# A change to a kernel

A Trainium2 kernel in Tile for eight cores. Each change is traced through the code before it is run; then its result is given, and at the end why.

## The inputs

From the reference program:

~~~python
D_MODEL = 2048
BATCH = 1
SEQ = 256
DEPTH = 1
N_META = 16
Q_BLOCK = 128
HEAD_DIM = 128
FOX_HEADS = 6
FOX_W = FOX_HEADS * HEAD_DIM
DIFF_HEADS = 4
DIFF_QK = 64
DIFF_V = 128
DIFF_W = DIFF_HEADS * DIFF_V
CONV_CH = 768
CONV_WIDTH = 31
MIX_W = FOX_W + DIFF_W + CONV_CH
D_FF = 5632
FFN_CONV = 3
EPS = 1e-6
SUBLN_EPS = 1e-5
FOX_SCALE = HEAD_DIM ** -0.5
DIFF_SCALE = DIFF_QK ** -0.5
O_FQ = 0
O_FK = O_FQ + FOX_W
O_FV = O_FK + FOX_W
O_FF = O_FV + FOX_W
O_DQ = O_FF + FOX_HEADS
O_DK = O_DQ + DIFF_HEADS * 2 * DIFF_QK
O_DV = O_DK + DIFF_HEADS * 2 * DIFF_QK
O_CG = O_DV + DIFF_W
N_IN = O_CG + 2 * CONV_CH
kernel_name = "hymba_fox_conformer_diffattn_block"
_drawn_inputs = setup_float32
def setup_float32(seed: int = 0) -> dict:
    key = jax.random.key(0)
    ks = jax.random.split(key, 24)
    f32 = jnp.float32
    def nrm(k, shape, scale):
        return jax.random.normal(k, shape, f32) * scale
    def gain(k, shape):
        return 1.0 + 0.05 * jax.random.normal(k, shape, f32)
    return {
        "x": nrm(ks[0], (BATCH, SEQ, D_MODEL), 1.0),
        "meta_tokens": nrm(ks[1], (N_META, D_MODEL), 1.0),
        "w_in": nrm(ks[2], (DEPTH, D_MODEL, N_IN), D_MODEL ** -0.5),
        "b_f": nrm(ks[3], (DEPTH, FOX_HEADS), 0.1),
        "lam_q1": nrm(ks[4], (DEPTH, DIFF_QK), 0.1),
        "lam_k1": nrm(ks[5], (DEPTH, DIFF_QK), 0.1),
        "lam_q2": nrm(ks[6], (DEPTH, DIFF_QK), 0.1),
        "lam_k2": nrm(ks[7], (DEPTH, DIFF_QK), 0.1),
        "g_sub": gain(ks[8], (DEPTH, DIFF_V)),
        "w_dw": nrm(ks[9], (DEPTH, CONV_WIDTH, CONV_CH), CONV_WIDTH ** -0.5),
        "b_dw": nrm(ks[10], (DEPTH, CONV_CH), 0.02),
        "ln_g": gain(ks[11], (DEPTH, CONV_CH)),
        "ln_b": nrm(ks[12], (DEPTH, CONV_CH), 0.02),
        "w_out": nrm(ks[13], (DEPTH, MIX_W, D_MODEL), MIX_W ** -0.5),
        "w_gate": nrm(ks[14], (DEPTH, D_MODEL, D_FF), D_MODEL ** -0.5),
        "w_up": nrm(ks[15], (DEPTH, D_MODEL, D_FF), D_MODEL ** -0.5),
        "w_ffn_conv": nrm(ks[16], (DEPTH, FFN_CONV, D_FF), FFN_CONV ** -0.5),
        "w_down": nrm(ks[17], (DEPTH, D_FF, D_MODEL), D_FF ** -0.5),
        "g_pre_mix": gain(ks[18], (DEPTH, D_MODEL)),
        "g_post_mix": gain(ks[19], (DEPTH, D_MODEL)),
        "g_pre_ffn": gain(ks[20], (DEPTH, D_MODEL)),
        "g_post_ffn": gain(ks[21], (DEPTH, D_MODEL)),
    }
def setup_float32(seed=0):
    import zlib
    import numpy as np
    out = dict(_drawn_inputs(seed))
    spreads = {}
    factors = {'lam_k1': 3.619, 'lam_q2': 3.831, 'b_dw': 3.338, 'ln_b': 6.34}
    for name, (base, spread) in spreads.items():
        noise = np.random.default_rng([zlib.crc32(name.encode()), seed]).standard_normal(out[name].shape)
        drawn = base * np.exp(spread * noise) if base else spread * noise
        out[name] = __import__('jax').numpy.asarray(drawn.astype(out[name].dtype))
    for name, factor in factors.items():
        out[name] = (out[name] * factor).astype(out[name].dtype)
    return out
def setup_inputs():
    return {k: jnp.asarray(v).astype(jnp.bfloat16) for k, v in setup_float32(0).items()}
~~~

## The kernel

This version passes the check below. Parts that the changes do not touch are left out, as marked.

~~~python
from contextlib import ExitStack
import concourse.bass as bass
import concourse.tile as tile
from concourse import mybir
AX = ("core_a", "core_b", "hbm")
BF = mybir.dt.bfloat16
F32 = mybir.dt.float32
A = mybir.AluOpType
AF = mybir.ActivationFunctionType
XAX = mybir.AxisListType.X
ET = mybir.EngineType
FOX_SCALE = 128.0 ** -0.5
DIFF_SCALE = 0.125
NEG = -1.0e30
LAM_INIT = 0.2
GROUP = [list(range(8))]
def input_shard_spec():
    return {
        "w_out": (None, AX, None),
        "w_gate": (None, None, AX),
        "w_up": (None, None, AX),
        "w_ffn_conv": (None, None, AX),
        "w_down": (None, AX, None),
    }
class InOrder:
    def __init__(self, tc, engine):
        self.tc, self.engine, self.last = tc, engine, None
        self.info = mybir.DependencyInfo(mybir.DependencyClass.NoSync, mybir.DependencyReason.DATA)
    def __getattr__(self, name):
        call = getattr(self.engine, name)
        def issue(*args, **kwargs):
            made = call(*args, **kwargs)
            if self.last is not None:
                self.tc.add_manual_dep(made.ins, self.last.ins.name, self.info, reason="order")
            self.last = made
            return made
        return issue
def kernel(tc, ins, outs):
    nc = tc.nc
    gp = InOrder(tc, nc.gpsimd)
    dv = InOrder(tc, nc.vector)
# ... lines 42 to 49 left out
    dep_order = mybir.DependencyInfo(mybir.DependencyClass.NoSync, mybir.DependencyReason.DATA)
    def after(a, b, info=dep_sync):
        tc.add_manual_dep(a.ins, b.ins.name, info, reason="order")
        return a
    def preload(name, prev):
        p = nc.scalar.preload_act_table_set(name)
        return after(p, prev, dep_order)
    def warm(dst, lhsT, rhs, n, prev):
        for _ in range(n):
            prev = after(nc.tensor.matmul(dst, lhsT=lhsT, rhs=rhs, start=True, stop=True), prev, dep_order)
        return prev
# ... lines 61 to 63 left out
    with tc.sbuf_pool(name="big", bufs=1) as big:
        T = lambda shape, dt, name: big.tile(shape, dt, name=name)
# ... lines 66 to 68 left out
        wo = T([128, 2, 2048], BF, "wo")
        wg = T([128, 16, 704], BF, "wg")
        wu = T([128, 16, 704], BF, "wu")
        wd = T([128, 6, 2048], BF, "wd")
        vt = T([128, 128], BF, "vt")
        vdw = T([62, 128], BF, "vdw")
# ... lines 75 to 80 left out
        gpost = T([128, 256], BF, "gpost")
        ident = T([128, 128], BF, "ident")
        ones = T([128, 128], BF, "ones")
        eps = T([128, 2], F32, "eps")
        onesf = T([128, 128], F32, "onesf")
        Q4 = T([128, 128], F32, "Q4")
        J = T([128, 8, 16], BF, "J")
# ... lines 88 to 90 left out
        xnT = T([128, 16, 272], BF, "xnT")
        vT = T([128, 128], F32, "vT")
        hT = T([128, 16, 33], F32, "hT")
        yT = T([128, 2, 8, 33], BF, "yT")
        comb = T([128, 16, 128], BF, "comb")
        stat = T([1, 2, 258], F32, "stat")
        rstat = T([8, 2, 258], F32, "rstat")
        recv = T([128, 2, 8, 8, 33], BF, "recv")
        send = T([128, 2, 8, 8, 33], BF, "send")
        agS = T([128, 2, 8, 33], BF, "agS")
        every = T([128, 2, 8, 8, 33], BF, "every")
        rsS = T([128, 33], F32, "rsS")
        rsR = T([128, 8, 33], F32, "rsR")
        drecv = T([128, 2, 2048], BF, "drecv")
        fin = T([128, 2, 256], BF, "fin")
        finall = T([128, 2, 8, 256], BF, "finall")
        sm = T([128, 64], F32, "sm")
        prv = T([128, 32], F32, "prv")
        sdum = T([1, 16], F32, "sdum")
        rdum = T([8, 16], F32, "rdum")
        h2r = T([128, 2, 256], F32, "h2r")
        h2p = T([128, 2, 2, 128], BF, "h2p")
        hot = T([128, 512], BF, "hot")[:]
        xa, xb, xm, xo = wd[:, 0, :], wd[:, 1, :], wd[0:16, 2, :], wd[0:33, 3, :]
        if True:
            dma = nc.sync.dma_start
            nc.vector.memset(hot, 0.0)
            with tc.psum_pool(name="hot", bufs=1) as hp:
                hps = hp.tile([128, 512], F32, name="hps")
                for _ in range(8):
# ... lines 121 to 139 left out
            dma(out=w3[:, :, 256:258], in_=wv[:, :, bass.ds(pf, 2)])
            dma(out=bfb[:], in_=ins["b_f"][:, bass.ds(rot * 2, 2)].to_broadcast([128, 2]))
            for i, n in enumerate(("lam_q1", "lam_k1", "lam_q2", "lam_k2")):
                dma(out=vt[55 + i:56 + i, 0:64], in_=ins[n][0:1, :])
            d_w1 = [dma(out=w1[:, 8 * i:8 * i + 8], in_=wv[:, 8 * i:8 * i + 8, bass.ds(p1, 256)]) for i in range(2)]
# ... lines 145 to 153 left out
            def big_dma(**kw):
                d = dma(**kw)
                after(d, chain[-3 if len(chain) > 2 else -2])
                chain.append(d)
            big_dma(out=wo[:, 0], in_=wov[:, 0])
            dma(out=vt[16:32, :], in_=ins["g_post_mix"][0].rearrange("(c p) -> c p", p=128))
            dma(out=vt[32:48, :], in_=ins["g_pre_ffn"][0].rearrange("(c p) -> c p", p=128))
            big_dma(out=wo[:, 1], in_=wov[:, 1])
            for j in range(3):
                dma(out=vt[64 + 5 * j:69 + 5 * j, :], in_=fc[j, 0:640].rearrange("(b p) -> b p", p=128))
            dma(out=vt[79:82, 0:64], in_=fc[:, 640:704])
            big_dma(out=wg[:, 0:2], in_=wgv[:, 0:2])
            dma(out=xo[0:16, :], in_=x[bass.ds(pid * 16, 16), :])
            dma(out=xo[16:32, :], in_=x[bass.ds(pid * 16 + 128, 16), :])
            dma(out=xo[32:33, :], in_=meta[bass.ds(ge1 + 14, 1), :])
            big_dma(out=wg[:, 2:4], in_=wgv[:, 2:4])
            for i in range(2, 6):
                big_dma(out=wg[:, 2 * i:2 * i + 2], in_=wgv[:, 2 * i:2 * i + 2])
            gp.memset(ident[:], 0.0)
            gp.affine_select(out=ident[:], in_=ident[:], pattern=[[-1, 128]], compare_op=A.not_equal, fill=1.0, base=0, channel_multiplier=1)
            gp.memset(ones[:], 1.0)
            gp.memset(onesf[:], 1.0)
            gp.memset(eps[:, 0:1], 1e-6)
# ... lines 177 to 179 left out
            gp.memset(sdum[:], 0.0)
            gp.memset(J[:], 0.0)
            gp.tensor_copy(out=J[0:16], in_=ident[0:16, 0:16].unsqueeze(1).to_broadcast([16, 8, 16]))
            gp.memset(J2[:], 0.0)
            gp.tensor_copy(out=J2[0:16], in_=ident[0:16, 0:16].unsqueeze(2).to_broadcast([16, 16, 8]))
            gp.memset(yT[:, :, 2:8, 32:33], 0.0)
        with tc.collective(replica_groups=GROUP, shared_outs=[rdum[:], rstat[:], recv[:], every[:], rsR[:], drecv[:], finall[:]], sems=13) as cc:
            s_st, s_a0, s_a1, s_ag0, s_ag1, s_rs, s_d0, s_d1, s_d2, s_f0, s_f1, s_x, s_f2 = cc.sems
            typ = ge3 + ge5
            def prep(arm, pps, tags, dg=None, wT=None, hb=None):
                turn = [0]
                def xtile(shape, dt, name):
                    t = tags[turn[0] % len(tags)]
                    turn[0] += 1
                    return pps.tile(shape, dt, name=name, tag=t, bufs=1 if t in ("pt", "x") else 2)
                if True:
                    junk, junk2 = (send[:, i].rearrange("p s c t -> p (s c t)")[:, 0:2048] for i in range(2))
                    vgT, Qm = prv[:, 0:16], prv[:, 16:32]
                    gp.memset(Qm, 1.0)
                    gp.affine_select(out=Qm, in_=Qm, pattern=[[-8, 16]], compare_op=A.is_ge, fill=0.0, base=0, channel_multiplier=1)
                    gp.affine_select(out=Qm, in_=Qm, pattern=[[8, 16]], compare_op=A.is_ge, fill=0.0, base=7, channel_multiplier=-1)
                    pvb = xtile([128, 16], BF, "pvb")
                    pe.transpose(pvb[:], vg[:], ident[:16, :16])
                    dv.tensor_copy(vgT, pvb[:])
                    tiles = ((xa, 128, 16), (xb, 128, 144), (xm, 16, 0))
                    def xtr(i, q, per, eng):
                        xt, n, off = tiles[i]
                        ps = xtile([128, per, n], BF, "xps")
                        for k in range(per):
                            c = q * per + k
                            pe.transpose(ps[:, k, :], xt[:n, 128 * c:128 * c + 128], ident[:n, :n])
                        if eng == "dv":
                            dv.tensor_tensor(out=xnT[:, q * per:(q + 1) * per, off:off + n], in0=ps[:], in1=vgT[:, q * per:(q + 1) * per].unsqueeze(2).to_broadcast([128, per, n]), op=A.mult)
                        else:
                            for k in range(per):
                                c = q * per + k
                                ac.activation(out=xnT[:, c, off:off + n], in_=ps[:, k, :], func=AF.Identity, scale=vgT[:, c:c + 1])
# ... lines 217 to 222 left out
                    def hot(n):
                        for _ in range(n):
                            pe.matmul(hb[:], lhsT=ident[:], rhs=xa[:, 0:512], start=True, stop=True)
# ... lines 226 to 238 left out
                    hot(2)
                    ac.activation(out=junk[:, 0:256], in_=xm2[:], func=AF.Square, accum_out=sm[:, 3:4])
                    ac.activation(out=junk, in_=xa, func=AF.Square, accum_out=sm[:, 0:1])
                    dv.tensor_tensor_reduce(out=junk2, in0=xb, in1=xb, scale=1.0, scalar=0.0, op0=A.mult, op1=A.add, accum_out=sm[:, 1:2])
                    def finish_norm():
                        pv, p16, pq = hb[:, 0:16], hb[:, 16:32], hb[:, 128:256]
                        pe.matmul(pv[0:16, 0:1], lhsT=Qm, rhs=sm[:, 3:4], start=True, stop=True)
                        Jf = J2[:].rearrange("p a b -> p (a b)")
                        pe.matmul(pq, lhsT=Jf, rhs=Jf, start=True, stop=True)
                        pe.matmul(p16, lhsT=J[:].rearrange("p a b -> p (a b)"), rhs=ident[:, 0:16], start=True, stop=True)
                        ac.copy(out=sm[:16, 2:3], in_=pv[0:16, 0:1])
                        ac.activation(out=sm[:, 4:7], in_=sm[:, 0:3], func=AF.Ln, scale=1.0 / 2048, bias=eps[:, 0:1])
                        ac.activation(out=rcol[:], in_=sm[:, 4:7], func=AF.Exp, scale=-0.5)
                        if arm == 2:
                            ac.preload_act_table_set("silu_and_others")
                        dv.tensor_copy(Q4[:], pq)
                        dv.tensor_copy(P16[:], p16)
                        for i, (xt, n, off) in enumerate(tiles):
                            dv.tensor_scalar(out=dgf[:n, i, :n], in0=ident[:n, :n], scalar1=rcol[:n, i:i + 1], scalar2=None, op0=A.mult)
                return finish_norm
            def w_out_stage(arm):
                consts()
                with tc.psum_pool(name="wps", bufs=4) as pp:
                    for c in range(16):
                        ps = pp.tile([128, 8, 33], F32, name="wo", tag="wo")
                        for k in range(2):
                            nc.tensor.matmul(ps[:], lhsT=wo[:, k, 128 * c:128 * c + 128], rhs=yT[:, k, :, :], start=(k == 0), stop=(k == 1))
                        if c % 2:
                            nc.vector.tensor_copy(send[:, c // 8, :, c % 8, :], ps[:])
                        else:
                            tl = nc.scalar.copy(out=send[:, c // 8, :, c % 8, :], in_=ps[:])
                        if c == 7:
                            cc.remote_dma_broadcast_einops(recv[:, 0], send[:, 0], remote_sem=s_a0, rearrange="R p S c t -> S p R c t")
                        if c == 15:
                            cc.remote_dma_broadcast_einops(recv[:, 1], send[:, 1], remote_sem=s_a1, rearrange="R p S c t -> S p R c t")
                    if arm == 2:
                        preload("natural_log_exp_and_others", tl)
            def mid(arm):
                with tc.sbuf_pool(name="md", bufs=1) as sb, tc.psum_pool(name="mps", bufs=4) as pp:
                    L = lambda shape, dt, name: sb.tile(shape, dt, name=name)
                    px = pp.tile([128, 16, 34], BF, name="px", tag="px", bufs=1)
                    for c in range(16):
                        tm = nc.tensor.transpose(px[:, c, 0:33], xo[:, 128 * c:128 * c + 128], ident[:33, :33])
                    nc.vector.tensor_copy(hT[:], px[:, :, 0:33])
                    dm = pp.tile([128, 512], F32, name="dm", tag="dm", bufs=1)
                    def wm(n, prev):
                        return warm(dm[:], ident[:], wo[:, 0, 0:512], n, prev)
                    tm = wm((8, 3, 0)[arm], tm)
                    mg = L([128, 16, 33], F32, "mg")
                    mgg = L([128, 16, 33], F32, "mgg")
                    hgT = L([128, 16, 33], F32, "hgT")
                    sq = L([128, 16, 33], BF, "sq")
                    sq2 = L([128, 16, 33], BF, "sq2")
                    rs = L([128, 33], F32, "rs")
                    h2 = L([128, 16, 33], F32, "h2")
                    gg = L([128, 16], F32, "gg")
                    nc.vector.tensor_tensor(out=gg[:], in0=vT[:, 16:32], in1=vT[:, 32:48], op=A.mult)
                    gp.tensor_tensor(out=hgT[:], in0=hT[:], in1=vT[:, 32:48].unsqueeze(2).to_broadcast([128, 16, 33]), op=A.mult)
                    pss = pp.tile([128, 512], F32, name="pss", tag="pss", bufs=1)[:, 0:33]
                    rds = []
                    bc8 = lambda v: v.unsqueeze(2).to_broadcast([128, 8, 33])
                    rsb = rs[:].unsqueeze(1).to_broadcast([128, 8, 33])
                    halves = (slice(0, 8), slice(8, 16))
                    for hf in range(2):
                        cs = halves[hf]
                        cc.wait_inc((s_a0, s_a1)[hf], 16, acquire=[recv[:, hf]])
                        ps = pp.tile([128, 8, 33], F32, name="rd", tag="wo")
                        rds.append(ps)
                        for s in range(8):
                            mm = nc.tensor.matmul(ps[:], lhsT=ident[:], rhs=recv[:, hf, s], start=(s == 0), stop=(s == 7))
                            if s == 0:
                                after(mm, tm, dep_order)
                        nc.scalar.activation(out=sq[:, cs, :], in_=ps[:], func=AF.Square)
                        dv.tensor_tensor(out=mgg[:, cs, :], in0=ps[:], in1=bc8(gg[:, cs]), op=A.mult)
                        dv.tensor_tensor(out=mg[:, cs, :], in0=ps[:], in1=bc8(vT[:, 16 + 8 * hf:24 + 8 * hf]), op=A.mult)
                        for c in range(8):
                            tm = after(nc.tensor.matmul(pss, lhsT=ones[:], rhs=sq[:, 8 * hf + c, :], start=(hf == 0 and c == 0), stop=(hf == 1 and c == 7)), mm, dep_order)
                        if hf == 0:
                            tm = wm((4, 4, 1)[arm], tm)
                    tm = wm(11, tm)
                    nc.scalar.activation(out=rs[:], in_=pss, func=AF.Ln, scale=1.0 / 2048, bias=eps[:, 0:1])
                    nc.scalar.activation(out=rs[:], in_=rs[:], func=AF.Exp, scale=-0.5)
                    for hf in range(2):
                        cs = halves[hf]
                        dv.tensor_tensor(out=mgg[:, cs], in0=mgg[:, cs], in1=rsb, op=A.mult)
                        dv.tensor_tensor(out=agS[:, hf], in0=mgg[:, cs], in1=hgT[:, cs], op=A.add)
                        cc.remote_dma_broadcast_einops(every[:, hf], agS[:, hf], remote_sem=(s_ag0, s_ag1)[hf], repeat="R p c t -> S p R c t")
                    for hf, eng in ((0, gp), (1, dv)):
                        cs = halves[hf]
                        eng.tensor_tensor(out=mg[:, cs], in0=mg[:, cs], in1=rsb, op=A.mult)
                        eng.tensor_tensor(out=h2[:, cs], in0=mg[:, cs], in1=hT[:, cs], op=A.add)
                        nc.scalar.activation(out=sq2[:, cs], in_=h2[:, cs], func=AF.Square)
                    pss2 = pp.tile([128, 512], F32, name="pss2", tag="pss", bufs=1)[:, 0:33]
                    for c in range(16):
                        mm = nc.tensor.matmul(pss2, lhsT=ones[:], rhs=sq2[:, c, :], start=(c == 0), stop=(c == 15))
                        if c == 0:
                            after(mm, tm, dep_order)
                    tm = wm(3, mm)
                    nc.scalar.activation(out=rsS[:], in_=pss2, func=AF.Ln, scale=1.0 / 2048, bias=eps[:, 0:1])
                    tl = nc.scalar.activation(out=rsS[:], in_=rsS[:], func=AF.Exp, scale=-0.5)
                    cc.remote_dma_broadcast_einops(rsR[:], rsS[:], remote_sem=s_rs, repeat="R p t -> S p R t")
                    preload("silu_and_others", tl)
                    for t in range(2):
                        for b in range(2):
                            dv.tensor_copy(h2p[:, t, b].rearrange("p (i j) -> p j i", j=8), h2[:, b::2, 16 * t:16 * t + 16])
                    ph = pp.tile([128, 2, 256], F32, name="ph", tag="wo")
                    for t in range(2):
                        for b in range(2):
                            tm = after(nc.tensor.matmul(ph[:, t, 128 * b:128 * b + 128], lhsT=h2p[:, t, b], rhs=ident[:], start=True, stop=True), tm, dep_order)
                    dv.tensor_copy(h2r[:], ph[:])
                    return tm
            def conv_send():
                return cc.remote_dma_broadcast_einops(rstat[:], stat[:], remote_sem=s_st, rearrange=None, repeat="R p a f -> S (R p) a f")
            def proj_ws(pool, w, h, tag):
                ps = pool.tile([128, 272], F32, name="pj", tag=tag)
                for c in range(16):
                    pe.matmul(ps[:], lhsT=w[:, c, 128 * h:128 * h + 128], rhs=xnT[:, c, :], start=(c == 0), stop=(c == 15))
                return ps
            def make_R(pool, tag):
                rp = pool.tile([128, 272], F32, name="rp", tag=tag, bufs=1 if tag == "pt" else 2)
                for i, (n, off) in enumerate(((128, 16), (128, 144), (16, 0))):
                    pe.matmul(rp[:, off:off + n], lhsT=onesf[:n, :], rhs=dgf[:n, i, :n], start=True, stop=True)
                nc.scalar.copy(out=Rb[:], in_=rp[:])
            def vec_T(pool, tag):
                pv = pool.tile([128, 128], BF, name="pv2", tag=tag, bufs=1 if tag == "pt" else 2)
                pe.transpose(pv[:], vt[:], ident[:])
                dv.tensor_copy(vT[:], pv[:])
            def wg_rest(prev):
                for i in range(6, 8):
                    after(dma(out=wg[:, 2 * i:2 * i + 2], in_=wgv[:, 2 * i:2 * i + 2]), prev)
            def attention(fox):
                conv_send()
                with tc.sbuf_pool(name="at", bufs=1) as sb, tc.psum_pool(name="aps", bufs=2) as pp:
                    L = lambda shape, dt, name: sb.tile(shape, dt, name=name)
                    hb = pp.tile([128, 512], F32, name="hb", tag="hb", bufs=1)
                    finish_norm = prep(0 if fox else 1, pp, ("pt", "sA", "sB", "sA", "sB"), hb=hb)
                    nm = 1 if fox else 2
                    nmap = 2 * nm
                    PM = 128
# ... lines 378 to 381 left out
                    E = L([128, 4], BF, "E")
# ... lines 383 to 390 left out
                    if fox:
                        U = L([128, 3, 272], BF, "U")
# ... lines 393 to 427 left out
                    if fox:
                        for i, (n, off) in enumerate(toks):
                            ps = pp.tile([128, 258], F32, name="pv", tag="sB")
# ... lines 431 to 439 left out
                    def v_tile(i):
                        n, off = toks[i]
                        ps = pp.tile([128, 256], BF, name="vtr", tag="sB")
                        for h in range(2):
                            pe.transpose(ps[:n, 128 * h:128 * h + 128], vTs[:, h, off:off + n], ident[:])
                        nc.scalar.mul(out=vs[:n, i, :], in_=ps[:n, :], mul=rcol[:n, i:i + 1])
# ... lines 446 to 461 left out
                    def lambdas():
                        pl = pp.tile([128, 2], F32, name="pl", tag="sB")
                        nc.vector.tensor_tensor(out=lam[0:64, 0:2], in0=vT[0:64, 55:59:2], in1=vT[0:64, 56:60:2], op=A.mult)
                        pe.matmul(pl[:], lhsT=onesf[0:64, :], rhs=lam[0:64, 0:2], start=True, stop=True)
                        nc.scalar.activation(out=lam[:, 2:4], in_=pl[:], func=AF.Exp)
                        nc.vector.tensor_tensor(out=nlam[:], in0=lam[:, 3:4], in1=lam[:, 2:3], op=A.subtract)
                        nc.vector.tensor_scalar(out=nlam[:], in0=nlam[:], scalar1=-LAM_INIT, scalar2=None, op0=A.add)
                        for i in (1, 3):
                            nc.vector.tensor_copy(coefM[32 * i:32 * i + 32, :], nlam[32 * i:32 * i + 32, :])
                        nc.vector.tensor_scalar(out=gs8[:], in0=vT[:, 54:55], scalar1=1.0 - LAM_INIT, scalar2=None, op0=A.mult)
                    for h in range(2):
                        ps = proj_ws(pp, w1, h, "sA")
                        if h == 0:
                            wg_rest(pe.last)
                            vec_T(pp, "pt")
                            if not fox:
                                v_tile(0)
                                v_tile(1)
                        elif not fox:
                            v_tile(2)
                        if fox:
                            nc.vector.scalar_tensor_tensor(out=qT[:, h, 0, :], in0=ps[:], scalar=FOX_SCALE, in1=Rb[:], op0=A.mult, op1=A.mult)
                            gp.tensor_copy(out=qM[:, h, 32 * h:32 * h + 2], in_=qT[:, h, 0, 14:16])
                        else:
                            for m in range(2):
                                P = slice(64 * m, 64 * m + 64)
                                i = 2 * h + m
                                nc.vector.scalar_tensor_tensor(out=qT[P, h, m, :], in0=ps[P, :], scalar=DIFF_SCALE, in1=Rb[P, :], op0=A.mult, op1=A.mult)
                                gp.tensor_copy(out=qM[P, i, 32 * i:32 * i + 2], in_=qT[P, h, m, 14:16])
                    if fox:
                        pc = pp.tile([128, 272], F32, name="pc", tag="pt", bufs=1)
                        ui = (1, 2, 0)
                        for n in range(6):
                            i, w = n // 2, n % 2
                            pe.matmul(pc[:], lhsT=lfx[:, i, w, :], rhs=U[:, ui[i], :], start=(n == 0), stop=(n == 5))
                        nc.scalar.copy(out=Crow[0:2, :], in_=pc[0:2, :])
                        nc.vector.tensor_tensor(out=Crow[32:34, :], in0=pc[0:2, :], in1=Crow[0:2, :], op=A.subtract)
                    ptM = L([128, 2, 258], BF, "ptM")
# ... lines 500 to 504 left out
                    def scores(g):
# ... lines 506 to 508 left out
                        ps = pp.tile([128, 2, 512 if blk == 0 else 256], F32, name="S", tag=tag)
# ... lines 510 to 517 left out
                    def smax(g, ps):
                        blk, hs = groups[g]
                        nk = 272 if blk == 0 else 144
                        u = sb.tile([128, 3, 2], F32, name="u", bufs=4)
                        e = sb.tile([128, 2, 272], BF, name="e", bufs=4)
                        nc.vector.reduce_max(out=u[:, 0, :], in_=ps[:, :, :nk], axis=XAX, negate=True)
                        for i in range(2):
                            nc.scalar.activation(out=e[:, i, :nk], in_=ps[:, i, :nk], func=AF.Exp, bias=u[:, 0, i:i + 1], accum_out=u[:, 1, i:i + 1])
                        return u, e
                    def norm(u):
                        dg = sb.tile([128, 2, 128], BF, name="dg", bufs=4)
                        nc.vector.reciprocal(u[:, 2, :], u[:, 1, :])
                        for i in range(2):
                            (gp if i else nc.vector).tensor_scalar(out=dg[:, i, :], in0=ident[:], scalar1=u[:, 2, i:i + 1], scalar2=c2[:, i:i + 1], op0=A.mult, op1=A.mult)
                        return dg
                    def heat(n):
                        for _ in range(n):
                            pe.matmul(hb[:, 0:256], lhsT=ident[:], rhs=wo[:, 0, 0:256], start=True, stop=True)
# ... lines 536 to 542 left out
                    psm = pp.tile([128, 512], F32, name="psm", tag="pt", bufs=1)
# ... lines 544 to 561 left out
                    pm = pp.tile([128, 4], F32, name="pm", tag="pt", bufs=1)
# ... lines 563 to 565 left out
                    def pv(h, parts):
                        pM = pp.tile([128, 512], F32, name="pM", tag="sB")
                        pAB = pp.tile([128, 384], F32, name="pAB", tag="sA")
# ... lines 569 to 580 left out
                    def pvo(h):
                        o = pp.tile([128, 512], F32, name="o", tag="sA")
                        hs = slice(128 * h, 128 * h + 128)
                        pe.matmul(o[:, 0:258], lhsT=vs[:, 2, hs], rhs=ptM[:, h, :], start=True, stop=False)
                        pe.matmul(o[:, 2:258], lhsT=vs[:, 0, hs], rhs=ptA[:, h, :], start=False, stop=False)
                        pe.matmul(o[:, 130:258], lhsT=vs[:, 1, hs], rhs=ptB[:, h, :], start=False, stop=True)
                        return o
                    def fin_head(h, o):
# ... lines 589 to 594 left out
                        else:
                            sq = sb.tile([128, 258], BF, name="sq", bufs=2)
                            rs = sb.tile([128, 258], F32, name="rs", bufs=2)
                            nc.scalar.activation(out=sq[:], in_=o[:, 0:258], func=AF.Square)
                            pn = pp.tile([128, 258], F32, name="pn", tag="sB")
# ... lines 600 to 621 left out
                    heat(6 if fox else 14)
                cc.wait_inc(s_st, 16, acquire=[rstat[:]])
            def conv():
                with ExitStack() as ctx:
                    sb = ctx.enter_context(tc.sbuf_pool(name="cv", bufs=1))
                    dg = sb.tile([128, 62, 128], BF, name="dg")
                    wT = sb.tile([128, 62], BF, name="wT")
                    with tc.psum_pool(name="cps", bufs=2) as pp:
                        hb = pp.tile([128, 512], F32, name="hb", tag="hb", bufs=1)
                        finish_norm = prep(2, pp, ("x", "a", "g", "a", "g"), dg, wT, hb)
                        L = lambda shape, dt, name: sb.tile(shape, dt, name=name)
# ... lines 633 to 636 left out
                        ND = 6
# ... lines 638 to 656 left out
                        st = pp.tile([128, 2, 512], F32, name="st", tag="st", bufs=1)
                        def conv_mm(h, part):
                            if part == 0:
                                pcs.append(pp.tile([128, 258], F32, name="pc", tag="g"))
                            for j in (range(ND, 18), range(18, 31))[part]:
                                pe.matmul(pcs[h][:], lhsT=dg[:, 31 * h + j, :], rhs=up[:, h, 14 + j:14 + j + 258], start=(j == ND), stop=(j == 30))
                        def conv_dve():
                            for j in range(ND):
                                for h in range(2):
                                    src, w = up[:, h, 14 + j:14 + j + 258], wTf[:, 31 * h + j:31 * h + j + 1]
                                    if j == 0:
                                        dv.tensor_scalar(out=acc[:, h, :], in0=src, scalar1=w, scalar2=None, op0=A.mult)
                                    else:
                                        dv.scalar_tensor_tensor(out=acc[:, h, :], in0=src, scalar=w, in1=acc[:, h, :], op0=A.mult, op1=A.add)
                        def conv_bias(h):
                            dv.tensor_scalar(out=acc[:, h, :], in0=acc[:, h, :], scalar1=vT[:, 48 + h:49 + h], scalar2=None, op0=A.add)
                        def conv_post(h, pc):
                            dv.scalar_tensor_tensor(out=u2[:, h, :], in0=pc[:], scalar=0.5, in1=acc[:, h, :], op0=A.mult, op1=A.add)
                            dv.tensor_tensor(out=sq[:, h, :], in0=u2[:, h, :], in1=u2[:, h, :], op=A.mult)
                        def conv_stat(h):
                            pe.matmul(st[:, 0, 0:258], lhsT=ones[:], rhs=u2[:, h, :], start=(h == 0), stop=(h == 1))
                            return pe.matmul(st[:, 1, 0:258], lhsT=ones[:], rhs=sq[:, h, :], start=(h == 0), stop=(h == 1))
                        pcs = []
                        conv_dve()
                        conv_mm(0, 0)
                        vec_T(pp, "a")
                        conv_bias(0)
                        conv_bias(1)
                        conv_mm(0, 1)
                        conv_post(0, pcs[0])
                        conv_mm(1, 0)
                        conv_mm(1, 1)
                        conv_stat(0)
                        conv_post(1, pcs[1])
                        cm = conv_stat(1)
                        nc.vector.tensor_copy(stat[:, 0], st[0:1, 0, 0:258])
                        nc.scalar.copy(out=stat[:, 1], in_=st[0:1, 1, 0:258])
                        wms = warm(hb[:], ident[:], wo[:, 0, 0:512], 4, cm)
                        conv_send()
                        cc.wait_inc(s_st, 16, acquire=[rstat[:]])
                        pmn = pp.tile([128, 258], F32, name="pmn", tag="a")
                        pe2 = pp.tile([128, 258], F32, name="pe2", tag="a")
                        m1 = nc.tensor.matmul(pmn[:], lhsT=M8[:], rhs=rstat[:, 0, :], start=True, stop=True)
                        m2 = after(nc.tensor.matmul(pe2[:], lhsT=M8[:], rhs=rstat[:, 1, :], start=True, stop=True), m1, dep_order)
                        after(m1, wms, dep_order)
                        wms = warm(hb[:], ident[:], wo[:, 0, 0:512], 12, m2)
                        wg_rest(m2)
                        va = L([128, 258], F32, "va")
                        d = L([128, 2, 258], F32, "d")
                        nc.scalar.activation(out=va[:], in_=pmn[:], func=AF.Square)
                        dv.tensor_tensor(out=va[:], in0=pe2[:], in1=va[:], op=A.subtract)
                        dv.tensor_scalar(out=va[:], in0=va[:], scalar1=0.0, scalar2=None, op0=A.max)
                        nc.scalar.activation(out=va[:], in_=va[:], func=AF.Ln, bias=eps[:, 0:1])
                        tl = nc.scalar.activation(out=va[:], in_=va[:], func=AF.Exp, scale=-0.5)
                        preload("silu_and_others", tl)
                        dy = L([128, 2, 8, 33], F32, "dy")
                        gp.memset(dy[:, :, 2:8, 32:33], 0.0)
                        for h in range(2):
                            dv.tensor_tensor(out=d[:, h, :], in0=u2[:, h, :], in1=pmn[:], op=A.subtract)
                        for h in range(2):
                            dv.tensor_tensor(out=dy[:, h, 0:2, 32], in0=d[:, h, 0:2], in1=va[:, 0:2], op=A.mult)
                            dv.tensor_tensor(out=dy[:, h, :, 0:32].rearrange("p r (t i) -> p t r i", t=2), in0=d[:, h, 2:258].rearrange("p (t r i) -> p t r i", t=2, r=8), in1=va[:, 2:258].rearrange("p (t r i) -> p t r i", t=2, r=8), op=A.mult)
                            tl = nc.scalar.activation(out=yT[:, h], in_=dy[:, h], func=AF.Silu, scale=vT[:, 50 + h:51 + h], bias=vT[:, 52 + h:53 + h])
            def consts():
                gp.memset(Sm[:], 0.0)
                for j in range(8):
                    gp.tensor_copy(out=Sm[:, j, :, j], in_=P16[:])
                gp.tensor_copy(out=comb[:, :, 0:64], in_=wg[:, :, 640:704])
            def tail(tm):
                nat = lambda v: v.rearrange("p (t r i) -> p t r i", t=2, r=8)
                sl33 = lambda v: v[:, :, 0:32].rearrange("p r (t i) -> p t r i", t=2)
                cc.wait_inc(s_x, 16, acquire=[rdum[:]])
                for hf in range(2):
                    cc.wait_inc((s_ag0, s_ag1)[hf], 16, acquire=[every[:, hf]])
                cc.wait_inc(s_rs, 16, acquire=[rsR[:]])
                with tc.sbuf_pool(name="ff", bufs=2) as sb, tc.psum_pool(name="fps", bufs=2) as pp:
                    act = sb.tile([128, 6, 256], BF, name="act", bufs=1)
                    dsend = sb.tile([128, 2, 2048], BF, name="dsend", bufs=1)
                    slb = sb.tile([128, 6, 256], F32, name="slb", bufs=1)
                    gp.memset(act[64:128, 5, :], 0.0)
                    def gate_post(b, pg):
                        P = 64 if b == 5 else 128
                        gs = sb.tile([128, 258], F32, name="gs")
# ... lines 740 to 742 left out
                        cv = sb.tile([128, 256], F32, name="cv")
# ... lines 744 to 749 left out
                    def up_post(b, pu):
                        P = 64 if b == 5 else 128
                        nc.vector.tensor_tensor(out=nat(act[:P, b, :]), in0=pu, in1=nat(slb[:P, b]), op=A.mult)
                    def block(w, b, tag, n=33):
                        ps = pp.tile([128, 8, 33], F32, name="fb", tag=tag)
                        for c in range(16):
                            lw = comb[:, c, :] if b == 5 else w[:, c, 128 * b:128 * b + 128]
                            mm = nc.tensor.matmul(ps[:, :, 0:n], lhsT=lw, rhs=every[:, c // 8, :, c % 8, 0:n], start=(c == 0), stop=(c == 15))
                            if first:
                                after(mm, first.pop(), dep_order)
                        return ps, mm
# ... lines 761 to 777 left out
                    us = sb.tile([64, 256], F32, name="us")
# ... lines 779 to 785 left out
                    def down(t, q):
                        pieces = ((512 * q, 512),) if (t, q) != (1, 3) else ((1536, 256), (1792, 256))
                        for i, (lo, w) in enumerate(pieces):
                            ps = pp.tile([128, 512], F32, name="dn", tag="dn")[:, 0:w]
                            for n, k in enumerate((0, 1, 2, 5, 3, 4)):
                                pe.matmul(ps, lhsT=act[:, k, 128 * t:128 * t + 128], rhs=wd[:, k, lo:lo + w], start=(n == 0), stop=(n == 5))
                            o = dsend[:, t, lo:lo + w]
                            if (q + i) % 2:
                                last = nc.scalar.copy(out=o, in_=ps)
                            else:
                                last = nc.vector.tensor_copy(o, ps)
                        return last
                    def exchange(t, lo, hi, sem):
                        cc.remote_dma_broadcast_einops(drecv[:, t, lo:hi], dsend[:, t, lo:hi], remote_sem=sem, rearrange="R (S p) f -> S (R p) f")
                    def reduce(t):
                        pf2 = pp.tile([128, 256], F32, name="pf2", tag="g")
                        for j in range(8):
                            pe.matmul(pf2[:], lhsT=Sm[:, j].rearrange("p a b -> p (a b)"), rhs=drecv[:, t, 256 * j:256 * j + 256], start=(j == 0), stop=(j == 7))
                        jk = sb.tile([128, 256], F32, name="jk")
                        yg = sb.tile([128, 256], F32, name="yg")
                        nc.scalar.activation(out=jk[:], in_=pf2[:], func=AF.Square, accum_out=sm[:, 16 + t:17 + t])
                        nc.vector.tensor_tensor(out=yg[:], in0=pf2[:], in1=gpost[:], op=A.mult)
                        return yg
                    def finish(t, yg, parts):
                        pq = pp.tile([128, 1], F32, name="pq", tag="u")
                        pe.matmul(pq[:], lhsT=Q4[:], rhs=sm[:, 16 + t:17 + t], start=True, stop=True)
                        nc.scalar.activation(out=sm[:, 20 + t:21 + t], in_=pq[:], func=AF.Ln, scale=1.0 / 2048, bias=eps[:, 0:1])
                        nc.scalar.activation(out=sm[:, 24 + t:25 + t], in_=sm[:, 20 + t:21 + t], func=AF.Exp, scale=-0.5)
                        for lo, hi, sem in parts:
                            nc.vector.scalar_tensor_tensor(out=fin[lo:hi, t], in0=yg[lo:hi], scalar=sm[lo:hi, 24 + t:25 + t], in1=h2r[lo:hi, t], op0=A.mult, op1=A.add)
                            cc.remote_dma_broadcast_einops(finall[lo:hi, t], fin[lo:hi, t], remote_sem=sem, repeat="R p f -> S p R f")
                    def store(t, parts):
                        for lo, hi, sem in parts:
                            cc.wait_inc(sem, 16, acquire=[finall[lo:hi, t]])
                            dma(out=ov[t, lo:hi], in_=finall[lo:hi, t])
                    p0, p1 = ((0, 128, s_f0),), ((0, 64, s_f1), (64, 128, s_f2))
                    preload("natural_log_exp_and_others", tl)
                    for q in range(4):
                        down(0, q)
# ... lines 825 to 829 left out
                    exchange(1, 1536, 2048, s_d2)
                    cc.wait_inc(s_d0, 16, acquire=[drecv[:, 0]])
                    finish(0, reduce(0), p0)
                    store(0, p0)
                    cc.wait_inc(s_d1, 16, acquire=[drecv[:, 1, 0:1536]])
                    cc.wait_inc(s_d2, 16, acquire=[drecv[:, 1, 1536:2048]])
                    finish(1, reduce(1), p1)
                    store(1, p1)
            for arm in tc.Switch(typ, 3):
                for eng in (gp, dv, ac, pe):
                    eng.last = None
                cc.remote_dma_broadcast_einops(rdum[:], sdum[:], remote_sem=s_x, repeat="R p f -> S (R p) f")
                if arm < 2:
                    attention(arm == 0)
                else:
                    conv()
                w_out_stage(arm)
                tail(mid(arm))
~~~

## The check

Each version is built for the chip and then run in the instruction-level simulator with its race detector on. The run must end, and the outputs must be finite and agree with the reference within bounds. A version can fail by a data race, a semaphore race, a deadlock, NaN or inf, wrong values, a read of memory that it has not written, or a refusal by the build. The simulator fills memory that was never written with NaN and refuses most reads of bytes that still belong to an earlier tile. Tile gives a tile its slot at its first write; tiles of one tag take their slots in the order in which the code first writes them, while other ready work may be reordered; a deadlock over slots is found when the kernel is built.

## Change 1, to the kernel above

~~~diff
--- before.py
+++ after.py
@@ -95,8 +95,11 @@
         comb = T([128, 16, 128], BF, "comb")
         stat = T([1, 2, 258], F32, "stat")
         rstat = T([8, 2, 258], F32, "rstat")
-        recv = T([128, 2, 8, 8, 33], BF, "recv")
-        send = T([128, 2, 8, 8, 33], BF, "send")
+        CUT = (slice(0, 10), slice(10, 16))
+        recv = [T([128, 8, c.stop - c.start, 33], BF, "recv") for c in CUT]
+        send = [T([128, 8, c.stop - c.start, 33], BF, "send") for c in CUT]
+        mgt = T([128, 16, 33], F32, "hgT")
+        ggt = T([128, 16], F32, "gg")
         agS = T([128, 2, 8, 33], BF, "agS")
         every = T([128, 2, 8, 8, 33], BF, "every")
         rsS = T([128, 33], F32, "rsS")
@@ -111,6 +114,7 @@
         h2r = T([128, 2, 256], F32, "h2r")
         h2p = T([128, 2, 2, 128], BF, "h2p")
         hot = T([128, 512], BF, "hot")[:]
+        hot2 = wd[:, 4:6, :]
         xa, xb, xm, xo = wd[:, 0, :], wd[:, 1, :], wd[0:16, 2, :], wd[0:33, 3, :]
         if True:
             dma = nc.sync.dma_start
@@ -183,7 +187,7 @@
             gp.memset(J2[:], 0.0)
             gp.tensor_copy(out=J2[0:16], in_=ident[0:16, 0:16].unsqueeze(2).to_broadcast([16, 16, 8]))
             gp.memset(yT[:, :, 2:8, 32:33], 0.0)
-        with tc.collective(replica_groups=GROUP, shared_outs=[rdum[:], rstat[:], recv[:], every[:], rsR[:], drecv[:], finall[:]], sems=13) as cc:
+        with tc.collective(replica_groups=GROUP, shared_outs=[rdum[:], rstat[:], recv[0][:], recv[1][:], every[:], rsR[:], drecv[:], finall[:]], sems=13) as cc:
             s_st, s_a0, s_a1, s_ag0, s_ag1, s_rs, s_d0, s_d1, s_d2, s_f0, s_f1, s_x, s_f2 = cc.sems
             typ = ge3 + ge5
             def prep(arm, pps, tags, dg=None, wT=None, hb=None):
@@ -193,7 +197,7 @@
                     turn[0] += 1
                     return pps.tile(shape, dt, name=name, tag=t, bufs=1 if t in ("pt", "x") else 2)
                 if True:
-                    junk, junk2 = (send[:, i].rearrange("p s c t -> p (s c t)")[:, 0:2048] for i in range(2))
+                    junk, junk2 = hot2[:, 0], hot2[:, 1]
                     vgT, Qm = prv[:, 0:16], prv[:, 16:32]
                     gp.memset(Qm, 1.0)
                     gp.affine_select(out=Qm, in_=Qm, pattern=[[-8, 16]], compare_op=A.is_ge, fill=0.0, base=0, channel_multiplier=1)
@@ -262,59 +266,51 @@
                     for c in range(16):
                         ps = pp.tile([128, 8, 33], F32, name="wo", tag="wo")
                         for k in range(2):
-                            nc.tensor.matmul(ps[:], lhsT=wo[:, k, 128 * c:128 * c + 128], rhs=yT[:, k, :, :], start=(k == 0), stop=(k == 1))
+                            mw = nc.tensor.matmul(ps[:], lhsT=wo[:, k, 128 * c:128 * c + 128], rhs=yT[:, k, :, :], start=(k == 0), stop=(k == 1))
                         if c % 2:
-                            nc.vector.tensor_copy(send[:, c // 8, :, c % 8, :], ps[:])
+                            nc.vector.tensor_copy(send[c // 10][:, :, c % 10, :], ps[:])
                         else:
-                            tl = nc.scalar.copy(out=send[:, c // 8, :, c % 8, :], in_=ps[:])
-                        if c == 7:
-                            cc.remote_dma_broadcast_einops(recv[:, 0], send[:, 0], remote_sem=s_a0, rearrange="R p S c t -> S p R c t")
+                            tl = nc.scalar.copy(out=send[c // 10][:, :, c % 10, :], in_=ps[:])
+                        if c == 9:
+                            cc.remote_dma_broadcast_einops(recv[0][:], send[0][:], remote_sem=s_a0, rearrange="R p S c t -> S p R c t")
                         if c == 15:
-                            cc.remote_dma_broadcast_einops(recv[:, 1], send[:, 1], remote_sem=s_a1, rearrange="R p S c t -> S p R c t")
+                            cc.remote_dma_broadcast_einops(recv[1][:], send[1][:], remote_sem=s_a1, rearrange="R p S c t -> S p R c t")
                     if arm == 2:
                         preload("natural_log_exp_and_others", tl)
-            def mid(arm):
+                return mw
+            def mid(arm, last):
                 with tc.sbuf_pool(name="md", bufs=1) as sb, tc.psum_pool(name="mps", bufs=4) as pp:
                     L = lambda shape, dt, name: sb.tile(shape, dt, name=name)
-                    px = pp.tile([128, 16, 34], BF, name="px", tag="px", bufs=1)
-                    for c in range(16):
-                        tm = nc.tensor.transpose(px[:, c, 0:33], xo[:, 128 * c:128 * c + 128], ident[:33, :33])
-                    nc.vector.tensor_copy(hT[:], px[:, :, 0:33])
                     dm = pp.tile([128, 512], F32, name="dm", tag="dm", bufs=1)
                     def wm(n, prev):
                         return warm(dm[:], ident[:], wo[:, 0, 0:512], n, prev)
-                    tm = wm((8, 3, 0)[arm], tm)
+                    tm = wm((3, 1, 1)[arm], last)
                     mg = L([128, 16, 33], F32, "mg")
                     mgg = L([128, 16, 33], F32, "mgg")
-                    hgT = L([128, 16, 33], F32, "hgT")
+                    hgT, gg = mgt, ggt
                     sq = L([128, 16, 33], BF, "sq")
                     sq2 = L([128, 16, 33], BF, "sq2")
                     rs = L([128, 33], F32, "rs")
                     h2 = L([128, 16, 33], F32, "h2")
-                    gg = L([128, 16], F32, "gg")
-                    nc.vector.tensor_tensor(out=gg[:], in0=vT[:, 16:32], in1=vT[:, 32:48], op=A.mult)
-                    gp.tensor_tensor(out=hgT[:], in0=hT[:], in1=vT[:, 32:48].unsqueeze(2).to_broadcast([128, 16, 33]), op=A.mult)
                     pss = pp.tile([128, 512], F32, name="pss", tag="pss", bufs=1)[:, 0:33]
-                    rds = []
-                    bc8 = lambda v: v.unsqueeze(2).to_broadcast([128, 8, 33])
                     rsb = rs[:].unsqueeze(1).to_broadcast([128, 8, 33])
                     halves = (slice(0, 8), slice(8, 16))
-                    for hf in range(2):
-                        cs = halves[hf]
-                        cc.wait_inc((s_a0, s_a1)[hf], 16, acquire=[recv[:, hf]])
-                        ps = pp.tile([128, 8, 33], F32, name="rd", tag="wo")
-                        rds.append(ps)
-                        for s in range(8):
-                            mm = nc.tensor.matmul(ps[:], lhsT=ident[:], rhs=recv[:, hf, s], start=(s == 0), stop=(s == 7))
-                            if s == 0:
+                    for hf, cs in enumerate(CUT):
+                        n = cs.stop - cs.start
+                        cc.wait_inc((s_a0, s_a1)[hf], 16, acquire=[recv[hf][:]])
+                        ps = pp.tile([128, n, 33], F32, name="rd", tag="wo")
+                        for r in range(8):
+                            mm = nc.tensor.matmul(ps[:], lhsT=ident[:], rhs=recv[hf][:, r], start=(r == 0), stop=(r == 7))
+                            if r == 0:
                                 after(mm, tm, dep_order)
                         nc.scalar.activation(out=sq[:, cs, :], in_=ps[:], func=AF.Square)
-                        dv.tensor_tensor(out=mgg[:, cs, :], in0=ps[:], in1=bc8(gg[:, cs]), op=A.mult)
-                        dv.tensor_tensor(out=mg[:, cs, :], in0=ps[:], in1=bc8(vT[:, 16 + 8 * hf:24 + 8 * hf]), op=A.mult)
-                        for c in range(8):
-                            tm = after(nc.tensor.matmul(pss, lhsT=ones[:], rhs=sq[:, 8 * hf + c, :], start=(hf == 0 and c == 0), stop=(hf == 1 and c == 7)), mm, dep_order)
+                        bcn = lambda v: v.unsqueeze(2).to_broadcast([128, n, 33])
+                        dv.tensor_tensor(out=mgg[:, cs, :], in0=ps[:], in1=bcn(gg[:, cs]), op=A.mult)
+                        dv.tensor_tensor(out=mg[:, cs, :], in0=ps[:], in1=bcn(vT[:, 16 + cs.start:16 + cs.stop]), op=A.mult)
+                        for c in range(cs.start, cs.stop):
+                            tm = after(nc.tensor.matmul(pss, lhsT=ones[:], rhs=sq[:, c, :], start=(c == 0), stop=(c == 15)), mm, dep_order)
                         if hf == 0:
-                            tm = wm((4, 4, 1)[arm], tm)
+                            tm = wm(1, tm)
                     tm = wm(11, tm)
                     nc.scalar.activation(out=rs[:], in_=pss, func=AF.Ln, scale=1.0 / 2048, bias=eps[:, 0:1])
                     nc.scalar.activation(out=rs[:], in_=rs[:], func=AF.Exp, scale=-0.5)
@@ -363,6 +359,13 @@
                 pv = pool.tile([128, 128], BF, name="pv2", tag=tag, bufs=1 if tag == "pt" else 2)
                 pe.transpose(pv[:], vt[:], ident[:])
                 dv.tensor_copy(vT[:], pv[:])
+            def own_tokens(pool, tag, bufs):
+                px = pool.tile([128, 16, 34], BF, name="px", tag=tag, bufs=bufs)
+                for c in range(16):
+                    pe.transpose(px[:, c, 0:33], xo[:, 128 * c:128 * c + 128], ident[:33, :33])
+                nc.scalar.copy(out=hT[:], in_=px[:, :, 0:33])
+                gp.tensor_tensor(out=ggt[:], in0=vT[:, 16:32], in1=vT[:, 32:48], op=A.mult)
+                gp.tensor_tensor(out=mgt[:], in0=hT[:], in1=vT[:, 32:48].unsqueeze(2).to_broadcast([128, 16, 33]), op=A.mult)
             def wg_rest(prev):
                 for i in range(6, 8):
                     after(dma(out=wg[:, 2 * i:2 * i + 2], in_=wgv[:, 2 * i:2 * i + 2]), prev)
@@ -479,6 +482,8 @@
                                 v_tile(1)
                         elif not fox:
                             v_tile(2)
+                        if h == 1:
+                            own_tokens(pp, "pt", 1)
                         if fox:
                             nc.vector.scalar_tensor_tensor(out=qT[:, h, 0, :], in0=ps[:], scalar=FOX_SCALE, in1=Rb[:], op0=A.mult, op1=A.mult)
                             gp.tensor_copy(out=qM[:, h, 32 * h:32 * h + 2], in_=qT[:, h, 0, 14:16])
@@ -684,6 +689,7 @@
                         conv_bias(1)
                         conv_mm(0, 1)
                         conv_post(0, pcs[0])
+                        own_tokens(pp, "a", 2)
                         conv_mm(1, 0)
                         conv_mm(1, 1)
                         conv_stat(0)
@@ -843,5 +849,4 @@
                     attention(arm == 0)
                 else:
                     conv()
-                w_out_stage(arm)
-                tail(mid(arm))
+                tail(mid(arm, w_out_stage(arm)))
~~~

### Trace

1. Hunks in order.
 - Tiles: `recv` and `send` become lists of two tiles, chunks 0–9 and 10–15. `mgt` (2112 B) and `ggt` (64 B) are new in `big`.
 - `hot2 = wd[:, 4:6, :]`.
 - `shared_outs`: `recv[0][:]` and `recv[1][:]`.
 - `prep`: `junk`, `junk2` move from `send` to `hot2`.
 - `w_out_stage`: the send is cut after c=9, and `mw` is returned.
 - `mid`: the transposes and the `gg`/`hgT` products go, the loop runs over `CUT`, and warm counts change.
 - `own_tokens`: new, called in attention (tag "pt") and in conv (tag "a").
 - The last line chains `mid(arm, w_out_stage(arm))`.

2. Tile allocation. The lines are `recv = [T([128, 8, c.stop - c.start, 33], BF, "recv") for c in CUT]` and the same with `"send"`. `T` is `big.tile(shape, dt, name=name)`, and the pool is `tc.sbuf_pool(name="big", bufs=1)`. Sizes per partition: 8·10·33·2 = 5280 B and 8·6·33·2 = 3168 B. Question: do the two `"recv"` tiles have separate slots? No tag is passed. Tiles of one tag share `bufs` slots, sized to the largest. The default tag is the tile's name: `u = sb.tile([128, 3, 2], F32, name="u", bufs=4)` is made anew on each `smax` call and asks for four slots, and `gs` in a `bufs=2` pool is made on each `gate_post` call. Those only make sense as rotation by name. So both `recv` tiles carry tag "recv" with one slot of 5280 B, and both `send` tiles carry tag "send" with one slot. The consequence for each pair is followed next.

3. `send`. `send[0]` is first written at c=0 and last read by the broadcast at c=9. `send[1]` is first written at c=10 by `nc.scalar.copy`. It takes the slot once the first broadcast has read `send[0]`. That order is satisfiable on its own: the local send needs nothing from chunk 1. It costs time only.

4. `recv`. Both tiles are named in one list, `shared_outs=[..., recv[0][:], recv[1][:], ...]`, at the opening of the collective, where peers must be able to write into them. `recv[0]` is released only after all its accessors, the last of which is `rhs=recv[hf][:, r]` at hf=0, r=7 in `mid`, inside the collective. `recv[1]` needs the same single slot at that same opening. The opening therefore waits for a release that depends on the matmuls which follow it. That is a cycle over one slot.

5. Does a later claim rescue it? Suppose `recv[1]` claims at its first local mention, the broadcast at c=15. It would still need the release of `recv[0]`, whose readers come later in `mid`. Broadcast c=15 comes before them in the code. Even if that were reordered, a core's local release says nothing about whether a peer has read its own `recv[0]`, so incoming chunk 1 could overwrite the peer's chunk 0. The overlap does not become correct under that reading either; the first failure would merely change its kind.

6. `mgt` and `ggt` have names "hgT" and "gg". The nearest printed name in `big` is "hT", which differs. The `md` pool no longer makes tiles of those names, and nothing in `big` collides with them.

7. `hot2`: `junk = hot2[:, 0]` is `wd[:, 4, :]`, 2048 bf16 wide, which suits `junk[:, 0:256]` and the full `xa` square. These are bytes of `wd`, whose loading lines are left out. Whichever way the load falls in the code, Tile tracks both accesses to the one tile `wd`; whether the load precedes the scratch in the code is not printed.

8. Cut indices. c=0 gives `send[0][:, :, 0, :]`; c=9 gives `send[0][:, :, 9, :]`, followed by the broadcast; c=10 gives `send[1][:, :, 0, :]`; c=15 gives index 5 of 6. The layout "R p S c t -> S p R c t" matches [128, 8, n, 33] on both sides. `s_a0` and `s_a1` each meet one wait of 16, as before.

9. `mid` loop. `ps` is [128, 10, 33] fp32 = 1320 B, then [128, 6, 33] = 792 B, both inside a 2 KiB bank. The `pss` group starts at c=0 and stops at c=15. `wm(1, tm)` writes `dm`, a separate tile, so it does not clear the `pss` bits. The later `halves` slices read `mgg` and `mg` fully written by 0–9 and 10–15.

10. `own_tokens`. `px` is 16·34·2 = 1088 B, one bank. In attention, tag "pt" has one slot: `pv2` is released by the `dv.tensor_copy` in `vec_T` at h=0, and `px` by `nc.scalar.copy` before `pc` or `psm` follow. In conv, tag "a" has two slots, and `px` is drained before `pmn` and `pe2`. The GpSimd products read `hT` and `vT` in SBUF only, so the Trainium skill's PSUM rule (the PSUM page bars GpSimd) is kept. `vT` is written by `vec_T` earlier in both arms, and `hT` by the scalar copy just above. Each transposed row has 33 elements; the PSUM page says an odd count zeroes the next half-word, which is the unused column 33.

11. `tm` starts from `last`, the final `w_out` matmul, so the PE order chain runs forward. Space is not at stake: the moved 2176 B leave `md`, and the shared slots take less than separate ones.

12. Weighing. Indices, banks, semaphores and `own_tokens` hold. The fault is the repeated name in a one-slot pool: `recv[0]` and `recv[1]` must be live together from the opening of the collective, yet share a slot whose release lies behind them. This needs no particular schedule and is expected as a slot deadlock found at the build. The overwrite in step 5 ranks below it. What remains uncertain is whether the builder separates tiles of equal name, which the `name="u", bufs=4` use speaks against.

Verdict before the run: it deadlocks (chance of passing: 10 in 100).

### Result

The version deadlocked.

~~~text
concourse.bass_interp.DeadlockException: Deadlock detected!
Tile recv_137 (needed by I-228, InstRemoteDMABroadcastHostgenTriggerAnt from kernel.py::190) is waiting for a slot of tag 'recv' (without tag= or offset=, a tile's tag is its name) of pool 'big' (bufs=1); all of that tag's slots are held by recv_136.
If the tiles on a line above must be live at the same time, raise bufs= for their tag or give some of them another tag.
Core 0, ins I-230, BassTileSwitchBlock from kernel.py::844 deadlocked waiting for instruction I-228, InstRemoteDMABroadcastHostgenTriggerAnt from kernel.py::190 to complete in instruction I-230
Core 0, ins I-3399, BassTilePoolBoundary (release boundary of pool big) from kernel.py::64 deadlocked waiting for instruction I-444, InstMatmult from kernel.py::32 to complete in instruction I-3399
Core 0, ins I-3399, BassTilePoolBoundary (release boundary of pool big) from kernel.py::64 deadlocked waiting for instruction I-3087, InstMatmult from kernel.py::763 to complete in instruction I-3399
Core 0, ins I-3399, BassTilePoolBoundary (release boundary of pool big) from kernel.py::64 deadlocked waiting for instruction I-2206, InstMatmult from kernel.py::763 to complete in instruction I-3399
Core 0, ins I-3399, BassTilePoolBoundary (release boundary of pool big) from kernel.py::64 deadlocked waiting for instruction I-1879, InstTensorCopy from kernel.py::271 to complete in instruction I-3399
Core 0, ins I-3399, BassTilePoolBoundary (release boundary of pool big) from kernel.py::64 deadlocked waiting for instruction I-671, InstMatmult from kernel.py::32 to complete in instruction I-3399
Core 0, ins I-3399, BassTilePoolBoundary (release boundary of pool big) from concourse/kerne
~~~

## Trying a fix

Step 4 found it: `recv_137`, needed by I-228 at line 190, waits for the slot of tag `recv` that `recv_136` holds (`bufs=1`). Both need own names. Step 3 was too mild: arms 1 and 2 still use `send[0]` when arm 0 writes `send[1]`, so that pair too.

~~~diff
--- before.py
+++ after.py
@@ -97,6 +97,6 @@
         rstat = T([8, 2, 258], F32, "rstat")
         CUT = (slice(0, 10), slice(10, 16))
-        recv = [T([128, 8, c.stop - c.start, 33], BF, "recv") for c in CUT]
-        send = [T([128, 8, c.stop - c.start, 33], BF, "send") for c in CUT]
+        recv = [T([128, 8, c.stop - c.start, 33], BF, f"recv{i}") for i, c in enumerate(CUT)]
+        send = [T([128, 8, c.stop - c.start, 33], BF, f"send{i}") for i, c in enumerate(CUT)]
         mgt = T([128, 16, 33], F32, "hgT")
         ggt = T([128, 16], F32, "gg")
~~~

Four names give four slots, so the opening can hold both receive tiles and each arm can fill both send tiles. Each pair takes 5280 + 3168 = 8448 B, as before the change. `mgt` and `ggt` keep 2176 B more in `big` during the arms, which likely fits. The greater risk is `hot2`: if a left-out load of `wd[:, 4:6]` precedes `prep`, the squares overwrite weights and the values come out wrong. Chance of passing: 80 in 100.

The patched version was refused by the build.

~~~text
ValueError: Not enough space for pool "cv" with 28.90625 kb per partition, max_allocated=0 in MemoryType.SB. There was 28.59375 kb per partition left
Pool allocated at kernel.py:631
~~~

### A second try, on top of the first

No slot message is printed this time, and another fault that the first one hid now shows. Pool `cv`, allocated at line 631, needs 28.90625 KiB = 29600 B, and 28.59375 KiB = 29280 B are left, so 320 B are missing. The name repair took no more than the old `recv` and `send`. Change 1 took the space: `mgt` (2112 B) and `ggt` (64 B) moved from `md`, which closes before the arm ends, into `big`, which lies under every arm's pools. Without them 31456 B would be left. Both must live from `own_tokens` to `mid`, so other bytes have to be freed in `big`. The startup scratch `hot` holds 512 bf16 = 1024 B. `h2p` has the same size and is first written late in `mid`, so one tile can serve both.

~~~diff
--- before.py
+++ after.py
@@ -114,5 +114,5 @@
         h2r = T([128, 2, 256], F32, "h2r")
         h2p = T([128, 2, 2, 128], BF, "h2p")
-        hot = T([128, 512], BF, "hot")[:]
+        hot = h2p[:].rearrange("p t b f -> p (t b f)")
         hot2 = wd[:, 4:6, :]
         xa, xb, xm, xo = wd[:, 0, :], wd[:, 1, :], wd[0:16, 2, :], wd[0:33, 3, :]
~~~

Freeing 1024 B leaves 30304 B for `cv`, 704 B above its need. The view has 2·2·128 = 512 columns, as before, and Tile makes the copies into `h2p` in `mid` wait for the startup matmuls that read the zeros. A left-out reader of `hot` after `mid` would see other values, which is unlikely for a startup scratch. The pools of the earlier arms likely fit already. The order of the `wd[:, 4:6]` load against `hot2` stays the main risk. Chance of passing: 80 in 100.

The patched version passed the check.

The run confirms both repairs together, but was not made on a chip. The patch cures both faults and keeps all that change 1 set out to do. It gives up separate bytes for `hot`, whose left-out readers were guessed to end before `mid`. Separate `send` names were not tested alone. "Both need own names" is too strict: own tags, or a second slot for the shared name, would also give each receive tile a slot. "other bytes have to be freed in `big`" is false: 320 B less in `cv` also suffices, for instance from `dy` (2112 B).

## Why change 1 failed

Two rules decide the case. By the first message, a tile without `tag=` or `offset=` has its name as tag, and where that tag has one slot two tiles of equal name cannot both be live. Before the change, one `recv` tile, indexed `recv[:, hf]`, and one `send` tile had no partner for their slots.

By the second, a pool opened in an arm has only what the pools still open leave. `big` is open under all arms, so a tile moved into it from `md` also counts while `cv` is open. Before the change, `hgT` and `gg` lay in `md`, which opens only after `cv` has closed.

On a chip. The build stops while the instructions are being ordered, so no program exists and nothing reaches a chip.

On a chip. The build stops while the instructions are being ordered, so no program exists and nothing reaches a chip.

The trace in hindsight. Steps 2 and 4 decided it and hold: one name gives one tag and one slot, and both tiles are needed at the collective's opening.

Step 3 is likely false for `send`: "That order is satisfiable on its own" and "It costs time only". The body is traced once per arm of `tc.Switch(typ, 3)`, so `send[0]` is used in all three arms, while `send[1]` is first written in the first. The slot's release lies behind all three. No run tested it with `recv` alone renamed. The patched version gives the send tiles separate names.

The first result settles step 12's doubt over equal names. Step 5's overwrite was never reached, and the separate slots exclude it. Step 7 rested on left-out `wd` loads, and the passing run shows no fault from `hot2`.

Step 11's "Space is not at stake" is false once the slots are separate. The 2176 B leave `md`, which is not open beside `cv`, and join `big`, which is. In the failing version the shared slots, 6336 B less than the old `recv` and `send`, hid this. With separate slots nothing offset it, and the next build found `cv` 320 B short.

To carry over. When a change splits one tile into several made by a comprehension or loop in a `bufs=1` pool, check whether each has its own name or tag, because equal names share a slot. Where they share one, check whether they must be live together, for instance in one `shared_outs` list, and count accessors over every Switch arm; if they must, give them separate names or tags, or raise `bufs=` for the one they share. When tiles move into an outer pool, add their bytes to every pool that opens beside it.
